# A change to a kernel

A Trainium2 kernel in Tile. Each change is traced through the code before it is run; then its result is given, and at the end why.

## The reference

~~~python
import jax, jax.numpy as jnp
from jax import lax
import numpy as np
D_MODEL = 1024
BATCH = 1
SEQ = 2048
DEPTH = 1
CHUNK = 64
Q_BLOCK = 128
N_HEADS = 8
D_LATENT = D_MODEL // 8
V_HEAD_DIM = 64
ATTN_WIDTH = N_HEADS * V_HEAD_DIM
IDX_HEADS = 8
IDX_DIM = 64
TOPK_MAX = 256
POOL_WINDOWS = (2, 4, 8, 16)
N_POOL_GROUPS = 4
POOL_WIDTH = D_MODEL // 2
POOL_GROUP = POOL_WIDTH // N_POOL_GROUPS
ROPE_THETA = 500000.0
ROPE_FRACTION = 4
D_FF = 11 * D_MODEL // 4
CONV_WIDTH = 3
LN_EPS = 1e-5
ALPHA = (2.0 * DEPTH) ** 0.25
BETA = (8.0 * DEPTH) ** -0.25
PROJ_SIZES = (N_HEADS * D_LATENT,
              D_LATENT,
              IDX_HEADS * IDX_DIM,
              IDX_HEADS,
              IDX_DIM,
              POOL_WIDTH,
              2 * D_MODEL)
PROJ_WIDTH = sum(PROJ_SIZES)
PROJ_SPLITS = tuple(int(v) for v in np.cumsum(PROJ_SIZES)[:-1])
kernel_name = "hybrid_sparse_pool_convffn_deepnorm"
def layer_norm(x, g, b):
    xf = x.astype(jnp.float32)
    mu = jnp.mean(xf, axis=-1, keepdims=True)
    var = jnp.mean(jnp.square(xf - mu), axis=-1, keepdims=True)
    return ((xf - mu) * lax.rsqrt(var + LN_EPS)).astype(x.dtype) * g + b
def rope_cos_sin(positions, dim):
    half = dim // ROPE_FRACTION // 2
    inv_freq = ROPE_THETA ** (-jnp.arange(half, dtype=jnp.float32) / half)
    ang = positions.astype(jnp.float32)[..., None] * inv_freq
    return jnp.cos(ang), jnp.sin(ang)
def apply_partial_rope(x, cos, sin):
    half = cos.shape[-1]
    r = 2 * half
    if x.ndim == 4:
        cos, sin = cos[:, :, None, :], sin[:, :, None, :]
    cos, sin = cos.astype(x.dtype), sin.astype(x.dtype)
    x1, x2 = x[..., :half], x[..., half:r]
    return jnp.concatenate([x1 * cos - x2 * sin, x2 * cos + x1 * sin, x[..., r:]], axis=-1)
def sparse_indexed_attention(q, k_lat, v_lat, q_idx, w_idx, k_idx):
    B, S, H, DL = q.shape
    topk = min(TOPK_MAX, S // 4)
    n_blocks = S // Q_BLOCK
    key_chunk = jnp.arange(S) // CHUNK
    attn_scale = DL ** -0.5
    idx_scale = IDX_DIM ** -0.5
    head_w_scale = IDX_HEADS ** -0.5
    gather = jax.vmap(lambda table, ids: table[ids])
    def one_block(blk):
        start = blk * Q_BLOCK
        qb = lax.dynamic_slice_in_dim(q, start, Q_BLOCK, axis=1)
        qib = lax.dynamic_slice_in_dim(q_idx, start, Q_BLOCK, axis=1)
        wib = lax.dynamic_slice_in_dim(w_idx, start, Q_BLOCK, axis=1)
        q_chunk = (start + jnp.arange(Q_BLOCK)) // CHUNK
        admissible = key_chunk[None, :] <= q_chunk[:, None]
        rel = jax.nn.relu(jnp.einsum('bqhd,bsd->bqhs', qib, k_idx).astype(jnp.float32) * idx_scale)
        idx_score = jnp.einsum('bqh,bqhs->bqs', wib.astype(jnp.float32) * head_w_scale, rel)
        idx_score = jnp.where(admissible[None], idx_score, -jnp.inf)
        _, sel = lax.top_k(idx_score, topk)
        valid = (sel // CHUNK) <= q_chunk[None, :, None]
        k_sel = gather(k_lat, sel)
        v_sel = gather(v_lat, sel)
        s = jnp.einsum('bqhd,bqkd->bqhk', qb, k_sel).astype(jnp.float32) * attn_scale
        s = jnp.where(valid[:, :, None, :], s, -jnp.inf)
        p = jax.nn.softmax(s, axis=-1).astype(v_sel.dtype)
        return jnp.einsum('bqhk,bqkd->bqhd', p, v_sel)
    out = lax.map(one_block, jnp.arange(n_blocks))
    return jnp.transpose(out, (1, 0, 2, 3, 4)).reshape(B, S, H, DL)
def multiscale_pool(u, w_pool, pool_scale):
    B, S, _ = u.shape
    cs = jnp.cumsum(u.astype(jnp.float32), axis=1)
    t = jnp.arange(S)
    means = []
    for g, w in enumerate(POOL_WINDOWS):
        csg = cs[..., g * POOL_GROUP:(g + 1) * POOL_GROUP]
        lagged = jnp.pad(csg, ((0, 0), (w, 0), (0, 0)))[:, :S]
        count = jnp.minimum(t + 1, w).astype(jnp.float32)[None, :, None]
        means.append((csg - lagged) / count)
    pooled = jnp.concatenate(means, axis=-1).astype(u.dtype) - u
    grouped = pooled.reshape(B, S, N_POOL_GROUPS, POOL_GROUP)
    mixed = jnp.einsum('bsgc,gcd->bsgd', grouped, w_pool).reshape(B, S, POOL_WIDTH)
    return mixed * pool_scale
def conv_ffn(x, conv_w, conv_b, w_up, w_down):
    h = x @ w_up
    h = lax.conv_general_dilated(h, conv_w[:, None, :], window_strides=(1,),
                                 padding=[(CONV_WIDTH - 1, 0)],
                                 dimension_numbers=('NWC', 'WIO', 'NWC'),
                                 feature_group_count=2 * D_FF) + conv_b
    gate, val = jnp.split(h, 2, axis=-1)
    return (jax.nn.silu(gate) * val) @ w_down
def setup_inputs(seed: int = 0) -> dict:
    key = jax.random.key(seed)
    ks = jax.random.split(key, 18)
    def nrm(k, shape, scale):
        return jax.random.normal(k, shape, jnp.float32) * scale
    x = nrm(ks[0], (BATCH, SEQ, D_MODEL), 1.0)
    offsets = jax.random.randint(ks[1], (BATCH, 1), 0, 4096, dtype=jnp.int32)
    positions = (offsets + jnp.arange(SEQ, dtype=jnp.int32)[None, :]).astype(jnp.int32)
    return {
        "x": x,
        "positions": positions,
        "w_in": nrm(ks[2], (DEPTH, D_MODEL, PROJ_WIDTH), D_MODEL ** -0.5),
        "w_uv": nrm(ks[3], (DEPTH, N_HEADS, D_LATENT, V_HEAD_DIM), D_LATENT ** -0.5),
        "w_attn_branch": nrm(ks[4], (DEPTH, ATTN_WIDTH, D_MODEL), ATTN_WIDTH ** -0.5),
        "w_pool": nrm(ks[5], (DEPTH, N_POOL_GROUPS, POOL_GROUP, POOL_GROUP), POOL_GROUP ** -0.5),
        "pool_scale": 1.0 + nrm(ks[6], (DEPTH, POOL_WIDTH), 0.1),
        "w_pool_branch": nrm(ks[7], (DEPTH, POOL_WIDTH, D_MODEL), POOL_WIDTH ** -0.5),
        "w_out": nrm(ks[8], (DEPTH, D_MODEL, D_MODEL), BETA * D_MODEL ** -0.5),
        "ln1_g": 1.0 + nrm(ks[9], (DEPTH, D_MODEL), 0.02),
        "ln1_b": nrm(ks[10], (DEPTH, D_MODEL), 0.02),
        "conv_w": nrm(ks[11], (DEPTH, CONV_WIDTH, 2 * D_FF), CONV_WIDTH ** -0.5),
        "conv_b": nrm(ks[12], (DEPTH, 2 * D_FF), 0.01),
        "w_ffn_up": nrm(ks[13], (DEPTH, D_MODEL, 2 * D_FF), D_MODEL ** -0.5),
        "w_ffn_down": nrm(ks[14], (DEPTH, D_FF, D_MODEL), BETA * D_FF ** -0.5),
        "ln2_g": 1.0 + nrm(ks[15], (DEPTH, D_MODEL), 0.02),
        "ln2_b": nrm(ks[16], (DEPTH, D_MODEL), 0.02),
    }
def reference(x, positions, w_in, w_uv, w_attn_branch, w_pool, pool_scale, w_pool_branch,
              w_out, ln1_g, ln1_b, conv_w, conv_b, w_ffn_up, w_ffn_down, ln2_g, ln2_b):
    B, S, _ = x.shape
    cos_q, sin_q = rope_cos_sin(positions, D_LATENT)
    cos_i, sin_i = rope_cos_sin(positions, IDX_DIM)
    for l in range(DEPTH):
        proj = x @ w_in[l]
        q, c_kv, q_idx, w_idx, k_idx, pool_in, gate_logits = jnp.split(proj, PROJ_SPLITS, axis=-1)
        q = apply_partial_rope(q.reshape(B, S, N_HEADS, D_LATENT), cos_q, sin_q)
        k_lat = apply_partial_rope(c_kv, cos_q, sin_q)
        q_idx = apply_partial_rope(q_idx.reshape(B, S, IDX_HEADS, IDX_DIM), cos_i, sin_i)
        k_idx = apply_partial_rope(k_idx, cos_i, sin_i)
        attn = sparse_indexed_attention(q, k_lat, c_kv, q_idx, w_idx, k_idx)
        attn = jnp.einsum('bshd,hde->bshe', attn, w_uv[l]).reshape(B, S, ATTN_WIDTH)
        branch_a = attn @ w_attn_branch[l]
        branch_b = multiscale_pool(pool_in, w_pool[l], pool_scale[l]) @ w_pool_branch[l]
        gate_a, gate_b = jnp.split(jax.nn.sigmoid(gate_logits), 2, axis=-1)
        mixed = (gate_a * branch_a + gate_b * branch_b) @ w_out[l]
        x = layer_norm(ALPHA * x + mixed, ln1_g[l], ln1_b[l])
        ffn = conv_ffn(x, conv_w[l], conv_b[l], w_ffn_up[l], w_ffn_down[l])
        x = layer_norm(ALPHA * x + ffn, ln2_g[l], ln2_b[l])
    return x
_drawn_inputs = setup_inputs
def setup_inputs(seed=0):
    import zlib
    import numpy as np
    out = dict(_drawn_inputs(seed))
    spreads = {}
    factors = {'ln1_g': 2.723, 'ln1_b': 2.801, 'conv_b': 8.0, 'ln2_g': 2.865, 'ln2_b': 2.858}
    for name, (base, spread) in spreads.items():
        noise = np.random.default_rng([zlib.crc32(name.encode()), seed]).standard_normal(out[name].shape)
        drawn = base * np.exp(spread * noise) if base else spread * noise
        out[name] = __import__('jax').numpy.asarray(drawn.astype(out[name].dtype))
    for name, factor in factors.items():
        out[name] = (out[name] * factor).astype(out[name].dtype)
    return out
~~~

## The kernel

This version passes the check below. Parts that the changes do not touch are left out, as marked.

~~~python
import heapq
import math
from contextlib import ExitStack
import concourse.bass as bass
import concourse.tile as tile
from concourse import mybir
from concourse.masks import make_identity
from concourse._compat import with_exitstack
F32 = mybir.dt.float32
F32R = mybir.dt.float32r
BF16 = mybir.dt.bfloat16
F16 = mybir.dt.float16
I32 = mybir.dt.int32
AF = mybir.ActivationFunctionType
OP = mybir.AluOpType
PSUM = bass.MemoryType.PSUM
S, D = 2048, 1024
P = 128
NB = S // P
G = 512
NG = S // G
RB = G // P
# ... lines 23 to 28 left out
HALO = 16
DFF = 2816
NF = DFF // P
EPS = 1e-5
ALPHA = 2.0 ** 0.25
C_Q, C_KV, C_IDX, C_POOL, C_GA, C_GB = 0, 1024, 1024, 1736, 2248, 3272
W_IDX = 712
ROT = 16
# ... lines 37 to 56 left out
P1AT = (2, 2)
P1N = 1
NFIRST = 1
# ... lines 60 to 66 stand in the diff
PIECE = 256
def drain(gen):
    for _ in gen:
# ... lines 70 to 117 left out
class Share:
    def __init__(self, gen, steps, of):
        self.gen, self.rate, self.credit, self.done = gen, steps / of, 0.0, False
    def tick(self):
        self.credit += self.rate
        while self.credit > 0 and not self.done:
            self.credit -= 1
            self.step()
# ... lines 126 to 133 left out
class Weights:
    def __init__(self, k, specs, pool=True, first=False, period=None):
        self.k, self.specs, self.pool, self.first, self.period = k, specs, pool, first, period
        self.raw, self.parts = {}, {}
# ... lines 138 to 153 left out
        for src in kept:
# ... lines 155 to 179 left out
    def get(self, i, ahead=3):
        self.split(i)
        for j in range(1, ahead + 1):
            self.load(i + j)
        self.split(i + 1)
        if self.period and i < self.period and self.period < len(self.specs):
            self.keep(i)
        return self.parts.pop(i)
class Kern:
    def __init__(self, ctx, tc, a, out):
# ... lines 190 to 199 left out
        self.first = self.front.enter_context(tc.tile_pool(name="early", bufs=1))
        self.rowpool = ExitStack()
        ctx.callback(self.rowpool.close)
        self.pre = self.rowpool.enter_context(tc.tile_pool(name="pre", bufs=8))
# ... lines 204 to 213 left out
    def T(self, shape, dt=F32):
        return self.big.tile(shape, dt, tag="s4", name=self._name("b"))
    def raw(self, shape):
        return self.T(shape)
    def M(self, shape, dt=F32):
        return self.mid.tile(shape, dt, tag="s2", name=self._name("m"))
    def C(self, shape, dt=F32, name="c"):
        n = self._name(name)
        return self.const.tile(shape, dt, tag=n, name=n)
    def sml(self, shape, dt=F32, tag="t", bufs=None):
        return self.sm.tile(shape, dt, tag=tag, name=self._name(tag), bufs=bufs)
    def PS1(self, shape=(P, 512), ahead=2):
        while len(self.open) > ahead:
            self.evict_step(self.open[0], True)
        return self.p1.tile(list(shape), F32, tag="p1", name=self._name("p1_"))
    def PS2(self, shape=(P, 1024)):
        return self.p2.tile(list(shape), F32, tag="p2", name=self._name("p2_"))
    def E(self, shape, dt=F32, name="e"):
        n = self._name(name)
        return self.first.tile(shape, dt, tag=n, name=n)
    def R(self, shape, dt=F32):
# ... lines 235 to 237 left out
        return self.rows8.tile(shape, dt, tag="rows", name=self._name("i"))
# ... lines 239 to 246 left out
    def L(self, shape, dt=F32):
        return self.more.tile(shape, dt, tag="more", name=self._name("l"))
# ... lines 249 to 251 left out
    def PS3(self, shape=(P, 2, 512)):
        return self.p3.tile(list(shape), F32, tag="p3", name=self._name("p3_"))
    def DT(self, shape, dt=F32, name="d"):
        n = self._name(name)
        return self.dram.tile(shape, dt, tag=n, name=n)
    def split(self, hi, lo, src, pool=False):
# ... lines 258 to 270 left out
    def split_new(self, src, pool=False):
        hi, lo = self.T(list(src.shape), F32R), self.T(list(src.shape), F32R)
        self.split(hi, lo, src, pool)
        return hi, lo
    def mm3(self, ps, ah, al, bh, bl, first, last, onto=False):
        mm = self.nc.tensor.matmul
        return [mm(ps, ah, bh, start=first, stop=False, skip_group_check=onto),
                mm(ps, ah, bl, start=False, stop=False, skip_group_check=onto),
                mm(ps, al, bh, start=False, stop=last, skip_group_check=onto)]
    def store(self, dst, src):
        self.stores.append((dst, src))
    def after(self, n, f):
        if n == 0:
            f()
        else:
            self.late.append([n, f])
# ... lines 287 to 289 left out
    def when(self, time, f):
# ... lines 291 to 355 left out
        for _ in range(2):
# ... lines 357 to 396 left out
    def setup(self):
# ... lines 398 to 410 left out
        self.d_cv = [self.DT([G, DL], name="cv") for _ in range(NG)]
        self.d_xT = [[self.DT([P, 2, 2, G], name="xT") for _ in range(DC // 2)] for _ in range(NG)]
        self.d_qi = [self.DT([P, IH * ID], name="qi") for _ in range(NB)]
        self.d_kT = [self.DT([P, G], name="kT") for _ in range(NG)]
        self.d_q = [self.DT([P, H, G], name="q") for _ in range(NG)]
        self.d_gm = [self.DT([P, DC, 2, G], name="gm") for _ in range(NG)]
        self.d_msk = [self.DT([P, P * (b + 1)], BF16, name="msk") for b in range(NB)]
        self.d_at = [self.DT([P, 4, G], name="at") for _ in range(NG)]
# ... lines 419 to 425 stand in the diff
            v = w[:, c0:c0 + n].rearrange("(k p) c -> p k c", p=P)
            return [v[:, 0:4], v[:, 4:8]]
        wpb = self.a["w_pool_branch"][0].rearrange("(k p) c -> p k c", p=P)
        specs = []
        self.wi = Weights(self, [cols(C_IDX, 256), cols(C_IDX + 256, 256), cols(C_IDX + 512, 200)], pool=False,
                          first=True)
        def block(c0):
            return [w[:, c0:c0 + P].rearrange("(k p) c -> p k c", p=P)]
        for g in range(NG):
# ... lines 435 to 439 left out
        self.nab = len(specs) // NG
        self.ab = Weights(self, specs, period=self.nab)
    def load_x(self, g, pairs=range(DC // 2)):
        for c in pairs:
            t = self.T([P, 2, G])
# ... lines 445 to 447 left out
        for _ in range(n):
# ... lines 449 to 467 left out
    def proj_t(self, ps, w, pairs=range(DC // 2)):
        (wh, wl), = w
# ... lines 470 to 475 left out
    def proj_r(self, ps, w, rb, n, pairs=range(DC // 2)):
        r = slice(rb * P, (rb + 1) * P)
        for dc in (2 * c + i for c in pairs for i in range(2)):
            xh, xl = self.xt[dc // 2]
            wh, wl = w[dc // 4]
# ... lines 481 to 503 left out
    def proj_index(self, g, done):
        nc = self.nc
        if g < 2:
            rows = [self.pre.tile([P, 704], F32, tag="pre", name=self._name("pre")) for _ in range(RB)]
        else:
            rows = [self.T([P, 704]) for _ in range(RB)]
        self.rows[g] = rows
# ... lines 511 to 554 left out
    def finish_index(self, g):
        nc = self.nc
        rows = self.rows.pop(g)
        krs, kds = self.M([P, RB, DL]), self.M([P, RB, 2, ID])
        for rb in range(RB):
# ... lines 560 to 580 left out
        for rb in range(RB):
# ... lines 582 to 594 left out
        base = g * self.nab + 4
# ... lines 596 to 617 left out
        g, c, rows = self.qpend.pop(0)
# ... lines 619 to 629 left out
        base = g * self.nab
# ... lines 631 to 654 left out
        st = {"cur": u, "s": 1}
# ... lines 656 to 658 left out
        def add():
            cur, s = st["cur"], st["s"]
            nxt = self.T([P, HALO + G])
            lo = HALO - (win - 2 * s)
            nc.gpsimd.tensor_tensor(nxt[:, lo:], cur[:, lo:], cur[:, lo - s:HALO + G - s], op=OP.add)
            st["cur"], st["s"] = nxt, 2 * s
# ... lines 665 to 692 left out
        ps = self.PS1()
# ... lines 694 to 702 left out
        base = g * self.nab + 8
# ... lines 704 to 778 left out
        ps = self.PS2([P, IH, P])
# ... lines 780 to 784 left out
        hi = self.T(list(ps.shape), F32R)
        nc.scalar.activation(hi, ps, AF.Copy)
        yield self.clocks.act
        lo = self.T(list(ps.shape), F32R)
        nc.vector.tensor_tensor(lo, ps, hi.bitcast(F32), op=OP.subtract)
# ... lines 790 to 809 left out
            def add(rl):
                if h == 0:
                    nc.vector.tensor_scalar(row[:, lo:hi], rl, wsc, None, op0=OP.mult)
                else:
                    nc.vector.scalar_tensor_tensor(row[:, lo:hi], rl, wsc, row[:, lo:hi], op0=OP.mult, op1=OP.add)
                left[0] -= 1
# ... lines 816 to 856 left out
        for half in sets:
# ... lines 858 to 917 left out
        last = self.sml([P, 4], I32, tag="F", bufs=10)
# ... lines 919 to 931 left out
        for k, half in enumerate((sets[0], [b for one in sets[1:] for b in one])):
# ... lines 933 to 1006 left out
        g, rb = divmod(b, RB)
# ... lines 1008 to 1021 left out
    def scores(self, b, hf):
# ... lines 1023 to 1035 left out
        st = self.unit[(b, hf)] = {"p": [], "sum": self.sml([P, 4, 2], tag="ssum", bufs=10), "np": npc}
# ... lines 1037 to 1070 left out
    def values(self, b, hf):
        nc = self.nc
        st = self.unit.pop((b, hf))
        acc = []
# ... lines 1075 to 1093 left out
        def tail(oh, ol, r):
# ... lines 1095 to 1105 left out
            at = self.M([P, 2, 2, P])
# ... lines 1107 to 1126 left out
    def attention_start(self):
# ... lines 1128 to 1130 left out
        for b, _ in units:
            self.ends.append(self.ends[-1] + b + 1)
        self.spos, self.sdone = 0.0, False
        def chain():
            for b, hf in units:
                for part in self.scores(b, hf):
                    yield part * (b + 1)
        self.schain = chain()
    def ahead(self, tpos):
        t = tpos + LEAD
# ... lines 1141 to 1145 left out
        else:
            part = (t - self.ends[u]) / (self.ends[u + 1] - self.ends[u])
            target = self.ends[u + 1] + part * (self.ends[u + 2] - self.ends[u + 1])
        self.scores_to(target)
    def scores_to(self, target):
        while not self.sdone and self.spos < target - 1e-6:
            step = next(self.schain, None)
            if step is None:
                self.sdone = True
            else:
# ... lines 1156 to 1161 stand in the diff
            if u + 1 == len(self.units):
                self.wab = [self.mix_load("w_attn_branch", k, True) for k in range(4)]
# ... lines 1164 to 1169 stand in the diff
    def load_norm(self, g, b):
        t = []
        for n in (g, b):
            v = self.T([P, D])
            self.nc.sync.dma_start(v, self.a[n].partition_broadcast(P).rearrange("p o d -> p (o d)"))
            t.append(v)
        return t
    def moments(self, y):
        nc = self.nc
        st = self.sml([P, 2, nc.vector.BN_STATS_DIM], tag="bn")
        for i in range(2):
            nc.vector.bn_stats(st[:, i], y[:, i * 512:(i + 1) * 512])
        mv = self.sml([P, nc.vector.BN_AGGR_DIM], tag="mv")
        nc.vector.bn_aggr(mv, st)
        return mv
    def layer_norm(self, y, gb):
# ... lines 1186 to 1190 left out
        nc.vector.scalar_tensor_tensor(y, y, mv[:, 0:1], gb[0], op0=OP.subtract, op1=OP.mult)
        nc.vector.scalar_tensor_tensor(y, y, r, gb[1], op0=OP.mult, op1=OP.add)
# ... lines 1193 to 1203 left out
    def mix_load_half(self, n, pool):
        c, kk = divmod(n, DC // 2)
        t = self.T([P, 2, 512])
        src = self.a["w_out"][0].rearrange("(k p) c -> p k c", p=P)
        self.nc.sync.dma_start(t, src[:, 2 * kk:2 * kk + 2, c * 512:(c + 1) * 512])
        hi, lo = ((self.T if c else self.L)([P, 2, 512], F32R) for _ in range(2))
        self.split(hi, lo, t, pool)
        return hi, lo
    def transpose_x1(self, b, y):
        ps = self.PS3([P, DC, P]) if self.p3 else self.PS2([P, DC, P])
        for dc in range(DC):
            self.nc.tensor.transpose(ps[:, dc], y[:, dc * P:(dc + 1) * P], self.ident)
        t = (self.T if b // RB + 1 == NG else self.L)([P, DC, P])
        self.nc.scalar.activation(t, ps, AF.Copy)
        rb = b % RB
        self.nc.scalar.dma_start(self.d_x1T[b // 8][:, b // RB % 2, :, rb * P:(rb + 1) * P], t)
        self.nc.scalar.dma_start(self.d_x1[b], y)
    def combine_x(self, hf):
        nc = self.nc
        for k in range(4):
            u, v = self.T([P, 2, G]), self.T([P, 2, G])
            nc.sync.dma_start(u, self.d_x1T[hf][:, :, k])
            nc.sync.dma_start(v, self.d_x1T[hf][:, :, k + 4])
            yield
            b11, b12, b21, b22 = u[:, 0], u[:, 1], v[:, 0], v[:, 1]
            nc.vector.tensor_tensor(b11, b12, b11, op=OP.subtract)
            nc.vector.tensor_tensor(b12, b22, b12, op=OP.subtract)
            nc.vector.tensor_tensor(b22, b22, b11, op=OP.subtract)
# ... lines 1232 to 1237 stand in the diff
        def load_at(g):
            t = [self.L([P, 2, G]) for _ in range(2)]
            for i in range(2):
# ... lines 1241 to 1243 left out
        def load_gm(n):
            if n < NG * DC:
                gm = [self.M([P, G]) for _ in range(2)]
                for i, t in enumerate(gm):
# ... lines 1248 to 1253 left out
        for g in range(NG):
            at = [self.split_new(t) for t in nxt]
            mixed = []
            for dc in range(DC):
                load_gm(g * DC + dc + 2)
                gm = gms.pop(0)
                ps = self.PS1()
                cs = slice(dc * P, (dc + 1) * P)
                for k in range(4):
                    wh, wl = self.wab[k]
# ... lines 1264 to 1268 left out
                mx = self.T([P, 2, G], F32R)
# ... lines 1270 to 1274 left out
            if g == 0:
                gb = self.load_norm("ln1_g", "ln1_b")
            ys = []
            for rb in range(RB):
                y = self.T([P, D])
                b = g * RB + rb
                nc.sync.dma_start(y, self.a["x"][0, b * P:(b + 1) * P, :])
                ys.append(y)
            beside = None
            if g + 1 < NG:
                nxt = load_at(g + 1)
                order = [(rb, c) for rb in range(RB) for c in range(2)]
                if g == 2:
                    beside = Share(self.combine_x(0), 8, 8)
# ... lines 1289 to 1295 stand in the diff
                ps = self.PS1()
                for dc in range(DC):
                    wh, wl = self.wo[c * 4 + dc // 2]
                    self.mm3(ps, mixed[dc][:, 0, r], mixed[dc][:, 1, r], wh[:, dc % 2], wl[:, dc % 2],
                             dc == 0, dc == DC - 1)
                nc.vector.scalar_tensor_tensor(ys[rb][:, cs], ys[rb][:, cs], ALPHA, ps, op0=OP.mult, op1=OP.add)
                if c:
                    b = g * RB + rb
                    self.layer_norm(ys[rb], gb)
                    self.after(5 if rb > 1 and g + 1 == NG else 3 if rb + 1 < RB else 4, lambda b=b, y=ys[rb]: self.transpose_x1(b, y))
                if beside:
                    beside.tick()
# ... lines 1308 to 1310 left out
    def up_load(self, q):
        if q >= 2 * NF or q in self.uraw:
            return
        j, part = divmod(q % NF, 2)
        c0 = part * DFF + 2 * j * P
        up = self.a["w_ffn_up"][0].rearrange("(k p) c -> p k c", p=P)
# ... lines 1317 to 1340 left out
    def x_load(self, hf, p):
        src = {0: self.d_x1T[hf][:, 0, :4], 4: self.d_x1T[hf][:, 0, 4:], 6: self.d_x1T[hf][:, 1, 4:],
# ... lines 1343 to 1348 left out
    def x_split(self, hf, p):
        nc = self.nc
        out = self.xs[hf, p] = []
        for lo in self.xraw1.pop((hf, p)):
            hi = self.T([P, 2, G], F32R)
# ... lines 1354 to 1356 left out
    def ffn_ahead(self):
        nc = self.nc
        rows = self.M([2 * NF, 4, P])
# ... lines 1360 to 1370 left out
    def at(self, time, f, *args):
        self.plan.append((time, len(self.plan), f, args))
    def emit(self, until):
        while self.plan and self.plan[0][0] < until:
            _, _, f, args = self.plan.pop(0)
            f(*args)
    def norm_stages(self, y, gb, act, dst):
        nc = self.nc
        mu, v, r, t = (self.sml([P, 1], tag=x, bufs=6) for x in ("nm", "nv", "nr", "nt"))
        if act:
            s, q = (self.sml([P, 1], tag=x) for x in ("ls", "lq"))
            junk = self.M([P, D], BF16)
            nc.scalar.activation(junk, y, AF.Copy, accum_out=s)
            nc.vector.tensor_scalar(mu, s, -1.0 / D, None, op0=OP.mult)
            yield
            junk = self.M([P, D], BF16)
            nc.scalar.activation(junk, y, AF.Square, bias=mu, accum_out=q)
            nc.vector.tensor_scalar(v, q, 1.0 / D, EPS, op0=OP.mult, op1=OP.add)
        else:
            mv = self.moments(y)
            nc.vector.tensor_scalar(v, mv[:, 1:2], EPS, None, op0=OP.add)
            nc.vector.tensor_scalar(mu, mv[:, 0:1], -1.0, None, op0=OP.mult)
        yield
        nc.gpsimd.tensor_tensor(r, v, self.mhalf, op=OP.pow)
        nc.vector.scalar_tensor_tensor(y, y, mu, gb[0], op0=OP.add, op1=OP.mult)
        nc.vector.scalar_tensor_tensor(t, r, v, r, op0=OP.mult, op1=OP.mult)
        nc.vector.tensor_scalar(t, t, -0.5, 1.5, op0=OP.mult, op1=OP.add)
        nc.vector.tensor_tensor(r, r, t, op=OP.mult)
# ... lines 1399 to 1418 stand in the diff
            for name in hi:
                at(t + hi[name], self.up_hi, q, name)
                at(t + lo[name], self.up_lo, q, name)
            for p in range(NSTEP):
                at(t + p * STEP, self.up_product, q, p)
            for p, when in ((0, 1.0), (1, 2.0), (2, 3.15), (3, 4.0), (5, 6.0), (6, 7.18)):
                at(t + when * STEP + 0.01, self.up_post, q, p)
            for i, when in ((1, 17.0), (0, 20.2)):
                at(t + when, self.conv_first, q, i)
            for i, when in ((1, 18.2), (0, 21.5)):
                at(t + when, self.conv_second, q, i)
            for i, when in ((1, 20.2), (0, 22.8)):
                at(t + when, self.conv_third, q, i)
            for i, when in ((1, 22.4), (0, 24.2)):
                at(t + when, self.silu, q, i)
# ... lines 1434 to 1460 stand in the diff
        w = self.uparts.pop((q, ("A11", "S2", "S3", "S1", "A12", "A22", "S4")[p]))
        made = self.made[q, p] = []
        for k in range(4):
            xh, xl = self.xs[hf, p][k // 2]
            made += self.mm3(dst, w[0][:, k], w[1][:, k], xh[:, k % 2], xl[:, k % 2], p < 4 and k == 0, k == 3, p > 3)
    def up_post(self, q, p):
        nc = self.nc
        f0, f1 = self.quads[q]
        if p == 0:
            u2 = self.u2[q] = self.M([P, 512])
            nc.scalar.activation(u2, f0[:, 0], AF.Copy)
            return
        u2 = self.u2[q]
        if p == 1:
            self.apart(nc.vector.tensor_tensor(u2, f1[:, 1], u2, op=OP.add), q, 2)
        elif p == 2:
            u3 = self.u3[q] = self.M([P, 512])
            nc.vector.tensor_tensor(u3, f1[:, 0], u2, op=OP.add)
        elif p == 3:
            self.apart(nc.vector.tensor_tensor(f1[:, 1], f0[:, 1], self.u3[q], op=OP.add), q, 4)
# ... lines 1481 to 1486 left out
    def conv_of(self, q, i):
        hf, r = divmod(q, NF)
        n = r % 2 * NF + r // 2 * 2 + i
        return hf, n, self.quads[q][i].rearrange("p q r -> p (q r)")
    def conv_first(self, q, i):
        nc, cw = self.nc, self.cw
        hf, n, v = self.conv_of(q, i)
# ... lines 1494 to 1500 left out
    def conv_second(self, q, i):
        hf, n, v = self.conv_of(q, i)
# ... lines 1503 to 1505 left out
    def conv_third(self, q, i):
        hf, n, v = self.conv_of(q, i)
# ... lines 1508 to 1511 left out
    def silu(self, q, i):
# ... lines 1513 to 1517 left out
        for c in range(2):
            nc.scalar.activation(g[:, c:c + 1], a[:, c:c + 1], AF.Copy, scale=g[:, c:c + 1])
    def gated(self, q, i):
        hf, n, v = self.conv_of(q, i)
# ... lines 1522 to 1528 stand in the diff
        nc.vector.tensor_tensor(he[:, :, 0], hl[:, :, 1], cw[:, 1], op=OP.mult)
# ... lines 1530 to 1643 stand in the diff
        nc.vector.tensor_scalar(v, mv[:, 1:2], EPS, None, op0=OP.add)
        nc.gpsimd.tensor_tensor(r, v, self.mhalf, op=OP.pow)
        for c in cs:
            nc.vector.scalar_tensor_tensor(y[:, c], y[:, c], mv[:, 0:1], gb[0][:, c], op0=OP.subtract, op1=OP.mult)
# ... lines 1648 to 1656 stand in the diff
                yield WAIT
            yield from self.index_scores(g)
        blocks = [b for g in groups for b in range(g * RB, (g + 1) * RB) if b >= 2]
        yield from self.select(blocks)
    def run(self):
        self.qpend, self.rows, self.wi_parts, self.keyed, self.selected = [], {}, [], -1, 1
        self.early, self.xr, self.xraw = {}, {}, {}
        self.qraw, self.qs, self.unit, self.avq, self.tails = {}, {}, {}, [], []
        self.pair, self.spill = {}, []
# ... lines 1666 to 1671 stand in the diff
        self.psc = self.M([4, P])
        self.nc.sync.dma_start(self.psc, self.a["pool_scale"].rearrange("o (g p) -> (o g) p", p=P))
        self.setup()
        self.wi.raw[0] = [self.wi.load_one(0, 0)]
        self.load_x(0, range(1, 2))
        self.wi.raw[0].append(self.wi.load_one(0, 1))
# ... lines 1678 to 1684 left out
        for g in range(NG):
            self.run_to_end(self.proj_index(g, done))
            while self.spill:
                self.store(*self.spill.pop(0))
            done = self.finish_index(g)
        self.load_parts(0, range(NFIRST, DC // 2))
        with self.tc.manual_schedule():
            for g in range(NG):
# ... lines 1693 to 1731 left out
~~~

## The check

Each version is built for the chip and then run in the instruction-level simulator with its race detector on. The run must end, and the outputs must be finite and agree with the reference within bounds. A version can fail by a data race, a semaphore race, a deadlock, NaN or inf, wrong values, a read of memory that it has not written, or a refusal by the build. The simulator fills memory that was never written with NaN and refuses most reads of bytes that still belong to an earlier tile. Tile gives a tile its slot at its first write; tiles of one tag take their slots in the order in which the code first writes them, while other ready work may be reordered; a deadlock over slots is found when the kernel is built.

## Change 1, to the kernel above

~~~diff
--- before.py
+++ after.py
@@ -60,7 +60,7 @@
 NSTEP = 7
 STEP = 2.72
 PERIOD = NSTEP * STEP
-LASTF = 6
+DSTEPS = 7 * (DFF // P // 2)
 FINE = "fine"
 WAIT = "wait"
 SCAN = 2.2
@@ -419,7 +419,9 @@
         self.d_x1 = [self.DT([P, D], name="x1") for _ in range(NB)]
         self.d_x1T = [self.DT([P, 2, DC, G], name="x1T") for _ in range(2)]
         self.d_c = [self.DT([P, 4, 4, G], name="xc") for _ in range(2)]
-        self.d_h = [[self.DT([P, 1024], name="h") for _ in range(NF)] for _ in range(2)]
+        self.d_h = [[self.DT([P, 2, 512], name="h") for _ in range(NF)] for _ in range(2)]
+        self.d_hs = [[self.DT([P, 3, 512], name="hs") for _ in range(NF // 2)] for _ in range(2)]
+        self.d_wt = [self.DT([P, 4, 512], name="wt") for _ in range(NF // 2)]
         self.I = {}
         w = self.a["w_in"][0]
         def cols(c0, n):
@@ -1156,6 +1158,7 @@
                 self.spos += step
     def attention(self):
         tpos = 0
+        sums = self.combine_w()
         for u, (b, hf) in enumerate(self.units):
             self.ahead(tpos)
             self.scores_to(self.ends[u + 1])
@@ -1164,6 +1167,8 @@
             for _ in self.values(b, hf):
                 tpos += 1
                 self.ahead(tpos)
+                if tpos > 24 and tpos % 4 == 0:
+                    next(sums, None)
                 yield
         while self.avq or self.tails:
             self.advance(0)
@@ -1232,6 +1237,25 @@
             nc.vector.tensor_tensor(b21, b21, b22, op=OP.subtract)
             self.store(self.d_c[hf][:, 0:2, k], u)
             self.store(self.d_c[hf][:, 2:4, k], v)
+            yield
+    def combine_w(self):
+        nc = self.nc
+        w = self.a["w_ffn_down"][0]
+        for j in range(NF // 2):
+            b11, b12, b21, b22 = t = [self.M([P, 512]) for _ in range(4)]
+            for i, o in enumerate(t):
+                r = (2 * j + i // 2) * P
+                nc.sync.dma_start(o, w[r:r + P, i % 2 * 512:(i % 2 + 1) * 512])
+            yield
+            yield
+            nc.gpsimd.tensor_tensor(b11, b12, b11, op=OP.subtract)
+            nc.gpsimd.tensor_tensor(b12, b22, b12, op=OP.subtract)
+            yield
+            nc.gpsimd.tensor_tensor(b22, b22, b11, op=OP.subtract)
+            nc.gpsimd.tensor_tensor(b21, b21, b22, op=OP.subtract)
+            yield
+            for i, o in enumerate(t):
+                self.store(self.d_wt[j][:, i], o)
             yield
     def mix_out(self):
         nc = self.nc
@@ -1289,7 +1313,7 @@
             else:
                 order = [(rb, c) for c in range(2) for rb in range(RB)]
                 beside = Share(self.ffn_ahead(), 8, 8)
-                self.plan_up()
+                self.plan_ffn()
             for rb, c in order:
                 r = slice(rb * P, (rb + 1) * P)
                 cs = slice(c * 512, (c + 1) * 512)
@@ -1399,20 +1423,33 @@
         nc.vector.scalar_tensor_tensor(y, y, r, gb[1], op0=OP.mult, op1=OP.add)
         self.store(dst, y)
     def ffn(self):
-        yield from self.up()
-        yield from self.down()
-    def plan_up(self):
-        at = self.at
+        with self.tc.manual_schedule():
+            for n in range(2 * (NF * NSTEP + DSTEPS) + 8):
+                self.emit((n + 1) * STEP - 0.001)
+                yield STEP
+            self.emit(1e9)
+        for _ in range(3):
+            yield 0
+        self.last_rows()
+    def plan_ffn(self):
         self.ab, self.quads, self.u2, self.u3 = {}, {}, {}, {}
         self.hl = self.C([P, 2 * NF, 2], name="hl")
         self.he = self.C([P, 2 * NF, 2], name="he")
+        half = NF * PERIOD + DSTEPS * STEP
+        for hf in range(2):
+            self.plan_up(hf, hf * half)
+            self.plan_down(hf, hf * half + NF * PERIOD)
+        self.plan.sort()
+    def plan_up(self, hf, base):
+        at = self.at
         lo = {"A11": -5.4, "S2": -2.8, "S3": -1.5, "S1": -0.2, "A12": 2.4, "A22": 3.7, "S4": 5.0}
         hi = {"A11": -7.5, "S2": -5.3, "S1": -4.6, "S3": -2.7, "A12": 0.1, "A22": 0.6, "S4": 3.4}
-        for q in range(2 * NF):
-            t = q * PERIOD
+        for r in range(NF):
+            q = hf * NF + r
+            t = base + r * PERIOD
             if q == 0:
                 at(-42, self.up_load, 0)
-            at(max(t - 27, -20), self.up_load, q)
+            at(max(t - 27, base - 20 if hf == 0 else t - 27), self.up_load, q)
             for when, *args in ((-8.0, "S1", "A21", "A22", OP.add), (-6.7, "S2", "S1", "A11", OP.subtract),
                                 (-4.1, "S3", "A11", "A21", OP.subtract), (1.1, "S4", "A12", "S2", OP.subtract)):
                 at(t + when, self.up_sum, q, *args)
@@ -1434,27 +1471,25 @@
             if q % 2:
                 for i, when in ((1, 25.2), (0, 26.4)):
                     at(t + when, self.gated, q, i)
-        for p, (a, b) in enumerate(((-38, -24), (-21, -14), (-18, -9), (-16, -4), (-0.6, 6.5), (-0.4, 9), (-0.2, 11.5))):
-            at(a, self.x_load, 0, p)
-            at(b, self.x_split, 0, p)
-        t = (NF - 1) * PERIOD
-        for p in range(NSTEP):
-            at(t + p * STEP - (3 if p == 0 else 0.1), self.x_load, 1, p)
-            at(t + (p + 1) * STEP + 7, self.x_split, 1, p)
-        at(NF * PERIOD + 11.7, self.halos)
-        self.combining = self.combine_x(1)
-        for n in range(8):
-            at((n // 2 + 4) * 2 * PERIOD + (12 if n % 2 else 0), next, self.combining)
-        t = 2 * NF * PERIOD
-        for n in range(3):
-            at(t - 16 + n, self.down_load, n)
-        for n in range(2):
-            at(t - 11 + 4 * n, self.down_split, n)
-        self.plan.sort()
+                for n, when in ((0, 27.8), (1, 31.2)):
+                    at(t + when, self.hidden_sums, q, n)
+                    at(t + when + 2.8, self.hidden_store, q, n)
+        if hf == 0:
+            rows = ((-38, -24), (-21, -14), (-18, -9), (-16, -4), (-0.6, 6.5), (-0.4, 9), (-0.2, 11.5))
+        else:
+            rows = ((-74, -62), (-62, -50), (-50, -38), (-38, -26), (-24, -12), (-2.6, 5.5), (-0.2, 9.5))
+        for p, (a, b) in enumerate(rows):
+            at(base + a, self.x_load, hf, p)
+            at(base + b, self.x_split, hf, p)
+        if hf == 0:
+            at(base + NF * PERIOD + 40, self.halos)
+            self.combining = self.combine_x(1)
+            for n in range(8):
+                at((n // 2 + 4) * 2 * PERIOD + (12 if n % 2 else 0), next, self.combining)
     def up_product(self, q, p):
         hf = q // NF
         if p == 0:
-            new = self.PS3 if q % 2 else self.PS2
+            new = self.PS3 if q % 2 != hf else self.PS2
             self.quads[q] = [new([P, 2, 512]) for _ in range(2)]
         f0, f1 = self.quads[q]
         dst = (f0[:, 0], f1[:, 1], f1[:, 0], f0[:, 1], f0[:, 0], f1[:, 0], f0[:, 1])[p]
@@ -1522,7 +1557,27 @@
         g = self.ab.pop((q - 1, i))
         del self.ab[q, i]
         self.nc.vector.tensor_tensor(g[:, 2:], v[:, :1022], g[:, 2:], op=OP.mult)
-        self.after(1, lambda: self.store(self.d_h[hf][q % NF // 2 * 2 + i], g))
+        self.hidden[i] = g
+    def hidden_sums(self, q, n):
+        nc = self.nc
+        (a11, a21), (a12, a22) = ((g[:, :512], g[:, 512:]) for g in self.hidden)
+        if n == 0:
+            s1, s2 = self.hsum = [self.M([P, 512]) for _ in range(2)]
+            nc.vector.tensor_tensor(s1, a21, a22, op=OP.add)
+            nc.vector.tensor_tensor(a21, a11, a21, op=OP.subtract)
+        else:
+            s1, s2 = self.hsum
+            s4 = self.M([P, 512])
+            self.hsum.append(s4)
+            nc.vector.tensor_tensor(s2, s1, a11, op=OP.subtract)
+            nc.vector.tensor_tensor(s4, a12, s2, op=OP.subtract)
+    def hidden_store(self, q, n):
+        hf, j = q // NF, q % NF // 2
+        store = self.nc.sync.dma_start
+        store(self.d_h[hf][2 * j + n].rearrange("p a r -> p (a r)"), self.hidden[n])
+        if n:
+            for i, t in enumerate(self.hsum):
+                store(self.d_hs[hf][j][:, i], t)
     def halos(self):
         nc, hl, he, cw = self.nc, self.hl, self.he, self.cw
         t = self.sml([P, 2 * NF], tag="he", bufs=1)
@@ -1530,114 +1585,136 @@
         nc.vector.tensor_tensor(t, hl[:, :, 0], cw[:, 0], op=OP.mult)
         nc.vector.tensor_tensor(he[:, :, 0], he[:, :, 0], t, op=OP.add)
         nc.vector.tensor_tensor(he[:, :, 1], hl[:, :, 1], cw[:, 0], op=OP.mult)
-    def up(self):
-        with self.tc.manual_schedule():
-            for n in range(2 * NF * NSTEP + 4):
-                self.emit((n + 1) * STEP - 0.001)
-                yield STEP
-            self.emit(1e9)
-            for _ in range(3):
-                yield 0
-    def down_load(self, i):
-        if i in self.draw or i >= NG * NF:
-            return
-        g, f = divmod(i, NF)
-        w, h = self.T([P, D]), self.T([P, 2, G], F32R)
-        self.nc.sync.dma_start(w, self.a["w_ffn_down"][0][f * P:(f + 1) * P, :])
-        self.nc.sync.dma_start(h[:, 1].bitcast(F32), self.d_h[g // 2][f][:, g % 2 * G:(g % 2 + 1) * G])
-        self.draw[i] = w, h
-    def down_split(self, i):
-        if i >= NG * NF:
-            return
-        nc = self.nc
-        w, h = self.draw[i]
-        self.dparts[i] = self.split_new_mixed(w), h
-        nc.scalar.activation(h[:, 0], h[:, 1].bitcast(F32), AF.Copy)
-        nc.vector.tensor_tensor(h[:, 1], h[:, 1].bitcast(F32), h[:, 0].bitcast(F32), op=OP.subtract)
-    def split_new_mixed(self, src):
-        hi, lo = self.T(list(src.shape), F32R), self.T(list(src.shape), F32R)
-        self.nc.scalar.activation(hi, src, AF.Copy)
-        self.nc.gpsimd.tensor_tensor(lo, src, hi.bitcast(F32), op=OP.subtract)
-        return hi, lo
-    def down(self):
-        nc = self.nc
-        gb = self.load_norm("ln2_g", "ln2_b")
-        norming = []
-        def tick():
-            for gen in list(norming):
-                if next(gen, "end") == "end":
-                    norming.remove(gen)
-        def out_rows(g, rb):
-            b = g * RB + rb
-            return self.out[0, b * P:(b + 1) * P, :]
-        def product(i, rb, c, first, last):
-            (wh, wl), h = self.dparts[i]
-            r, cs = slice(rb * P, (rb + 1) * P), slice(c * 512, (c + 1) * 512)
-            self.mm3(acc[rb][:, c], h[:, 0, r], h[:, 1, r], wh[:, cs], wl[:, cs], first, last)
-        def load_rows(g):
-            ys = []
-            for rb in range(RB):
-                y = self.T([P, D])
-                nc.sync.dma_start(y, self.d_x1[g * RB + rb])
-                ys.append(y)
-            return ys
-        def add(y, ps):
-            nc.vector.scalar_tensor_tensor(y, y, ALPHA, ps, op0=OP.mult, op1=OP.add)
-        def finish(g, rb, act):
-            y = ys[rb]
-            add(y, acc[rb].rearrange("p q r -> p (q r)"))
-            norming.append(self.norm_stages(y, gb, act, out_rows(g, rb)))
-        for g in range(NG):
-            acc = [self.PS2([P, 2, 512]) for _ in range(2)] + [self.PS3([P, 2, 512]) for _ in range(2)]
-            last = LASTF if g + 1 == NG else 0
-            head = 2 if g == 0 else 0
-            for f in range(NF - last):
-                i = g * NF + f
-                self.down_load(i + 3)
-                self.down_split(i + 2)
-                if f < head:
-                    if f == 0:
-                        yield 2.7
-                        continue
-                    for rbs in ((0, 1), (2, 3)):
-                        for n in range(head):
-                            for rb in rbs:
-                                for c in range(2):
-                                    product(g * NF + n, rb, c, n == 0, False)
-                else:
-                    for rb in range(RB):
-                        for c in range(2):
-                            product(i, rb, c, f == 0, f == NF - 1)
-                if f == NF - 3 - last:
-                    ys = load_rows(g)
-                if f:
-                    tick()
-                yield 5.4
-            if not last:
-                for rb in range(RB):
-                    finish(g, rb, True)
-        for f in range(NF - last, NF):
-            i = g * NF + f
-            self.down_load(i + 3)
-            self.down_split(i + 2)
-        yield 0
-        for rb in range(RB - 1):
-            for f in range(NF - last, NF):
-                for c in range(2):
-                    product(g * NF + f, rb, c, False, f == NF - 1)
-            finish(g, rb, False)
-            for _ in range(3):
-                tick()
-            yield 8.1
-        yield 0
-        y, ps = ys[RB - 1], acc[RB - 1]
+    def plan_down(self, hf, base):
+        at, J = self.at, NF // 2
+        D = J * STEP
+        for s in range(DSTEPS):
+            need = base + s * STEP
+            t = need - (24.0 * max(0, s - J) / (6 * J) if hf else 0)
+            at(t - 13.6, self.down_load, hf, s)
+            at(t - 7.0, self.down_hi, hf, s, 1)
+            at(t - 6.3, self.down_hi, hf, s, 0)
+            at(t - 6.2, self.down_lo, hf, s, 1)
+            at(t - 5.5, self.down_lo, hf, s, 0)
+            if hf == 0 or s < 6 * J:
+                at(need, self.down_product, hf, s, range(4))
+        for rp in range(4):
+            at(base + D + 0.2 + rp * 1.2, self.down_post, hf, 1, rp)
+            for k in (2, 3, 4):
+                at(base + k * D + 0.2 + rp * 2.1, self.down_post, hf, k, rp)
+            for n, k in enumerate((5, 7, 8, 9)):
+                at(base + 5 * D + 0.2 + (2 * rp + n // 2) * 2.72 + n % 2 * 1.3, self.down_post, hf, k, rp)
+            t = base + 6 * D + 0.2 + rp * 4.0
+            at(t, self.down_post, hf, 6, rp)
+            self.plan_norm(t + 0.9, hf, 4 + rp, rp % 2 == 0)
+        at(base + 2 * D - 2, self.down_rows, hf, 0)
+        at(base + 4 * D - 2, self.down_rows, hf, 1)
+        at(base + 5 * D - 2, self.down_norm)
+        if hf == 0:
+            for rp in range(4):
+                t = base + 7 * D + 0.2 + rp * 3.0
+                at(t, self.down_post, hf, 10, rp)
+                self.plan_norm(t + 0.9, hf, rp, rp % 2 == 0)
+        else:
+            part = 3 * 0.2267
+            for n, rp in enumerate((0, 2, 1, 3)):
+                t = base + 6 * D + n * J * part
+                for j in range(J):
+                    if rp < 3:
+                        at(t + j * part, self.down_product, hf, 6 * J + j, (rp,))
+                if rp < 3:
+                    t += J * part + 0.7
+                    at(t, self.down_post, hf, 10, rp)
+                    self.plan_norm(t + 0.9, hf, rp, False)
+    def plan_norm(self, t, hf, rb, act):
+        def stage():
+            if (hf, rb) not in self.norming:
+                b = 8 * hf + rb
+                self.norming[hf, rb] = self.norm_stages(self.ys[rb], self.gb, act, self.out[0, b * P:(b + 1) * P, :])
+            next(self.norming[hf, rb], None)
+        for n in range(3 if act else 2):
+            self.at(t + n * 2.4, stage)
+    def down_load(self, hf, s):
+        k, j = divmod(s, NF // 2)
+        h0, h1, hs = self.d_h[hf][2 * j], self.d_h[hf][2 * j + 1], self.d_hs[hf][j]
+        a = (h0[:, 0], hs[:, 1], h1[:, 0], h0[:, 1], hs[:, 0], h1[:, 1], hs[:, 2])[k]
+        w0, w1 = (self.a["w_ffn_down"][0][(2 * j + i) * P:(2 * j + i + 1) * P] for i in range(2))
+        wt = self.d_wt[j]
+        b = (w0[:, :512], wt[:, 3], w1[:, :512], wt[:, 1], wt[:, 0], wt[:, 2], w1[:, 512:])[k]
+        h, w, raw = self.T([P, 2, 512], F32R), self.T([P, 2, 512], F32R), self.M([P, 512])
+        self.nc.sync.dma_start(raw, b)
+        self.nc.sync.dma_start(h[:, 1].bitcast(F32), a)
+        self.draw[hf, s] = raw
+        self.dparts[hf, s] = h, w
+    def down_hi(self, hf, s, of):
+        h, w = self.dparts[hf, s]
+        src = self.draw[hf, s] if of else h[:, 1].bitcast(F32)
+        self.nc.scalar.activation((h, w)[of][:, 0], src, AF.Copy)
+    def down_lo(self, hf, s, of):
+        h, w = self.dparts[hf, s]
+        if of:
+            self.nc.gpsimd.tensor_tensor(w[:, 1], self.draw.pop((hf, s)), w[:, 0].bitcast(F32), op=OP.subtract)
+        else:
+            self.nc.vector.tensor_tensor(h[:, 1], h[:, 1].bitcast(F32), h[:, 0].bitcast(F32), op=OP.subtract)
+    def down_product(self, hf, s, rps):
+        k, j = divmod(s, NF // 2)
+        if j == 0 and k not in (2, 6):
+            new = self.PS3 if (k in (0, 4)) == (hf == 1) else self.PS2
+            self.acc[k] = [new([P, 2, 512]) for _ in range(2)]
+        m = self.acc[{2: 0, 6: 4}.get(k, k)]
+        h, w = self.dparts[hf, s]
+        for rp in rps:
+            r = slice(rp * P, (rp + 1) * P)
+            self.mm3(m[rp // 2][:, rp % 2], h[:, 0, r], h[:, 1, r], w[:, 0], w[:, 1],
+                     j == 0 and k not in (2, 6), j == NF // 2 - 1, k in (2, 6))
+    def down_rows(self, hf, n):
+        for rb in range(4 * n, 4 * n + 4):
+            y = self.ys[rb] = self.L([P, D])
+            self.nc.sync.dma_start(y, self.d_x1[8 * hf + rb])
+    def down_norm(self):
+        self.gb = self.load_norm("ln2_g", "ln2_b")
+    def down_post(self, hf, k, rp):
+        nc = self.nc
+        m = {n: t[rp // 2][:, rp % 2] for n, t in self.acc.items()}
+        c1, c2 = slice(0, 512), slice(512, 1024)
+        def onto(y, x):
+            nc.vector.scalar_tensor_tensor(y, y, ALPHA, x, op0=OP.mult, op1=OP.add)
+        def add(out, a, b):
+            nc.vector.tensor_tensor(out, a, b, op=OP.add)
+        if k in (1, 4) and rp % 2 == 0:
+            self.du[k, rp // 2] = self.L([P, 2, 512])
+        u2 = self.du[1, rp // 2][:, rp % 2]
+        u3 = self.du[4, rp // 2][:, rp % 2] if k > 3 else None
+        if k == 1:
+            nc.scalar.activation(u2, m[0], AF.Copy)
+        elif k == 2:
+            add(u2, m[1], u2)
+        elif k == 3:
+            onto(self.ys[rp][:, c1], m[0])
+        elif k == 4:
+            add(u3, m[3], u2)
+        elif k == 5:
+            onto(self.ys[4 + rp][:, c2], m[4])
+        elif k == 6:
+            add(self.ys[4 + rp][:, c1], m[5], self.ys[4 + rp][:, c1])
+        elif k == 7:
+            add(self.ys[4 + rp][:, c2], self.ys[4 + rp][:, c2], u3)
+        elif k == 8:
+            onto(self.ys[rp][:, c2], u2)
+        elif k == 9:
+            onto(self.ys[4 + rp][:, c1], u3)
+        else:
+            add(self.ys[rp][:, c2], m[4], self.ys[rp][:, c2])
+    def last_rows(self):
+        nc, rb, gb = self.nc, 3, self.gb
+        y, ps = self.ys[rb], self.acc[4][1][:, 1]
         st = self.sml([P, 2, nc.vector.BN_STATS_DIM], tag="bn")
         cs = [slice(c * 512, (c + 1) * 512) for c in range(2)]
-        for c in range(2):
-            for f in range(NF - last, NF):
-                product(g * NF + f, RB - 1, c, False, f == NF - 1)
-            add(y[:, cs[c]], ps[:, c])
-            nc.vector.bn_stats(st[:, c], y[:, cs[c]])
+        nc.vector.bn_stats(st[:, 0], y[:, cs[0]])
+        for j in range(NF // 2):
+            self.down_product(1, 6 * (NF // 2) + j, (rb,))
+        nc.vector.tensor_tensor(y[:, cs[1]], ps, y[:, cs[1]], op=OP.add)
+        nc.vector.bn_stats(st[:, 1], y[:, cs[1]])
         mv = self.sml([P, nc.vector.BN_AGGR_DIM], tag="mv")
         nc.vector.bn_aggr(mv, st)
         v, r, t = (self.sml([P, 1], tag=x) for x in ("lv", "lr", "lt"))
@@ -1648,9 +1725,10 @@
         nc.vector.scalar_tensor_tensor(t, r, v, r, op0=OP.mult, op1=OP.mult)
         nc.vector.tensor_scalar(t, t, -0.5, 1.5, op0=OP.mult, op1=OP.add)
         nc.vector.tensor_tensor(r, r, t, op=OP.mult)
+        b = 8 + rb
         for c in cs:
             nc.vector.scalar_tensor_tensor(y[:, c], y[:, c], r, gb[1][:, c], op0=OP.mult, op1=OP.add)
-            nc.sync.dma_start(out_rows(g, RB - 1)[:, c], y[:, c])
+            nc.sync.dma_start(self.out[0, b * P:(b + 1) * P, c], y[:, c])
     def scores_and_selection(self, groups):
         for g in groups:
             while self.keyed < g:
@@ -1666,6 +1744,7 @@
         self.held, self.qparts, self.asked, self.pressing = [], {}, set(), False
         self.uraw, self.usum, self.uparts, self.xraw1, self.xs = {}, {}, {}, {}, {}
         self.draw, self.dparts, self.p3, self.plan, self.made = {}, {}, None, [], {}
+        self.hidden, self.acc, self.ys, self.du, self.norming = [None, None], {}, {}, {}, {}
         self.load_x(0, range(1))
         self.posi = self.M([NB, P], I32)
         self.nc.sync.dma_start(self.posi, self.a["positions"].rearrange("o (b p) -> (o b) p", p=P))
~~~

### Trace

1. Hunks in order.
- `LASTF` becomes `DSTEPS = 7*11 = 77`.
- DRAM: `d_h` becomes [P,2,512]; `d_hs` (3x512) and `d_wt` (4x512) are new.
- `attention` advances `combine_w`, which uses four M tiles per pair on tag s2 and GpSimd.
- `plan_ffn`, `plan_up(hf, base)` and `plan_down` replace the serial up/down order.
- `up_product` swaps PS2/PS3 by `hf`.
- `gated` keeps `hidden`; `hidden_sums` and `hidden_store` are new.
- The seven-product down phase uses T, M and L tiles and two-bank PSUM tiles.
- `last_rows` finishes block 11; `run` initialises the dictionaries.

2. Is the weight algebra right? `b11 = b12 - b11` gives T1, and `b12 = b22 - b12` gives T3. `b22 = b22 - b11` gives T2, and `b21 = b21 - b22` gives -T4. The order `t = [b11, b12, b21, b22]` puts T1, T3, -T4, T2 at `wt[0..3]`. Each in-place subtraction reads values not yet overwritten. All four operands are SBUF, which GpSimd may access.

3. Hidden sums: `(a11, a21), (a12, a22)` come from `hidden[0]` and `hidden[1]`. Stage 0 makes S1 = a21+a22 and then overwrites a21 with S3 = a11-a21. Stage 1 makes S2 = S1-a11 and S4 = a12-S2. S1 precedes the overwrite. `hidden_store` puts (a11,S3) in `d_h[2j]`, (a12,a22) in `d_h[2j+1]`, and S1,S2,S4 in `d_hs`.

4. Products by `k`: 0 is a11·b11; 1 is S2·T2; 2 is a12·b21 onto acc 0; 3 is S3·T3; 4 is S1·T1; 5 is -a22·T4; 6 is S4·b22 onto acc 4.
Posts: u2 = P1, then += S2T2; `k == 3` gives row 1, column 1 as P1+P2. u3 = S3T3+u2. Posts 5 and 7 give the lower right as P5+u3; 8 and 10 give the upper right as u2+P5+P3; 9 and 6 give the lower left as u3-a22T4. This is the full product. ALPHA scales each y half exactly once, in posts 3, 5, 8 and 9.

5. Could the copied partial sums be taken too late? D = 11·2.72 = 29.92. Post 1 of acc 0 runs at D+0.2 to D+3.8, and `k = 2` starts at 2D. Post 5 of acc 4 ends by 5D+0.2+6·2.72 = 5D+16.52, before 6D. For `k` 0 and 4 `start` is true at j=0 in each bank; for 2 and 6 it is false. The Trainium skill's PSUM page says a matmul without first_mm adds where the bit is set and that VectorE and ScalarE accesses do not change bits. Each `m[rp // 2][:, rp % 2]` is one 2 KiB bank, so no other group's start clears it. The accumulation stands.

6. PSUM rotation. Half 0: q=20 is PS2, q=21 is PS3; then k0 PS2, k1 PS3, k3 PS3, k4 PS2, k5 PS3. q=21 is read until its `gated` at base-19.04+26.4 = base+7.36, and k1 starts at base+29.92. k3 needs acc 1, whose post 2 ends by 2D+6.5. k4 needs acc 0, released by post 3 by 3D+6.5. k5 needs acc 3, released by 4D+6.5.
Half 1: q=22 has 22%2=0 != 1, so PS3. acc 5 has its last post at 6D+12.2, before 7D. q=23 takes PS2 at 7D+19.04; post 10 of acc 4 ends at 7D+9.2. q=42 is PS3 and q=43 PS2; k0 then takes PS3. No cycle shows over these tiles.

7. DRAM write before read: the last pair of a half is q=21, stored at t+30.6 and t+34.0, which is base+11.56 and base+14.96. The first read of `d_h[20]` is s=10: 27.2-13.6 = base+13.6, after 11.56. `d_hs` of j=10 is read at s=21: 57.12-13.6 = 43.5, less 3.6 of advance in half 1. The earliest `d_h[21]` read is s=32, far later. All follow their writes in program order.

8. Does `combine_w` finish? It has five yields per j, so its last stores run on the 55th call. With `units` taken as sixteen blocks by two halves and `b + 1` steps each, tpos reaches 272; calls fall at 28, 32, ..., 272, which is 62. The lines forming `units` and the yields of `values` are left out; the stores are enough under that count. Flushing `stores` is also left out.

9. Down operands: `down_load` at -13.6 writes raw M and h[:,1]. `down_hi` of 1 at -7.0 first writes w[:,0]; `down_lo` of 1 at -6.2 writes w[:,1] and pops raw. h[:,0] comes at -6.3 and h[:,1] is reduced at -5.5. Every part precedes the product. F32R operand shapes are [P,128] and [P,512], with output [P,512] in one bank.

10. Half 1's tail: products 66 to 76 run by row block from 6D = 179.5. For s=76 the load advance is 24, so its last split is at 206.7-24-5.5 = 177.2. Parts are ready, and 22 T tiles are held. Order 0,2,1 makes the next product avoid the PSUM tile just finished. Block 3's eleven products are only in `last_rows`; `acc[4][1][:,1]` is its bank, and its c2 already holds ALPHA·x+u2 from post 8. The statistics of both halves follow their last adds. Output row is b=8+3=11.

11. Norm stages: with `act` there are two yields and three calls; without, one yield and two calls. Each generator reaches `store`. `down_norm` at 5D-2 precedes the first norm at 6D+1.1. Rows load at 2D-2 and 4D-2, before posts at 3D and 5D.

12. Second-half x: base is 22·19.04+77·2.72 = 628.3. `combine_x(1)` needs eight calls and its last is at 278.6; `x_load` starts at 554. Splits for p=5 and p=6 at 5.5 and 9.5 precede products at 13.6 and 16.3. `halos` at down base+40 follows the last first-half convolution and precedes the second half.

13. Slots: L needs eight rows and four sums, 12 tiles of 4 KiB; x of half 1 needs 28 T tiles in all, of which about 18 are live beside some 12 down tiles and two norm rows. The counts of tags `s4`, `s2` and `more` are left out, so no total can be formed. Releases shown above all come before the dependent new tile in the plan.

14. No printed line breaks order, shape or algebra. The riskiest new access is the read of `d_h[20]` at base+13.6, closed by `at(t + when + 2.8, self.hidden_store, q, n)` at base+11.56. The remaining risk is a slot deadlock in unprinted pool sizes, mainly in tag s2 during attention and tag s4 at the half boundary. The forecast is a pass.

Verdict before the run: it passes the check (chance of passing: 76 in 100).

### Result

The version passed the check.

## Why change 1 passed

A near version produced NaN or inf:

~~~text
NonfiniteError: h141_246 has 65536 nan elements, 100%
~~~

From that version to this one:

~~~diff
--- before.py
+++ after.py
@@ -1591,5 +1591,5 @@
         for s in range(DSTEPS):
             need = base + s * STEP
-            t = need - (24.0 * s / DSTEPS if hf else 0)
+            t = need - (24.0 * max(0, s - J) / (6 * J) if hf else 0)
             at(t - 13.6, self.down_load, hf, s)
             at(t - 7.0, self.down_hi, hf, s, 1)
~~~

The deciding place is the reload of the last hidden pair as the down phase starts. Let base be that phase's start. For `r = 21`, t is base − 19.04, so `at(t + when + 2.8, self.hidden_store, q, n)` with `when` 27.8 falls at base + 11.56. It writes `d_h[hf][20]`. `down_load` for s = 10 reads `h0[:, 0]` of that tile. In half 1 `24.0 * max(0, s - J) / (6 * J)` is 0 for s = 10, so the load falls at 27.2 − 13.6 = base + 13.6, which is 2.04 after the store. `emit` follows the sorted plan, so the store is written first and Tile orders the read after it.

The near version advanced every load of half 1 by `24.0 * s / DSTEPS`. At s = 10 that is 3.12, putting the load at base + 10.48, before the store. Tile then sees no writer, and the read meets NaN fill. The message's 65536 elements are 128 × 512, the shape of `h0[:, 0]`, all NaN. The prefix `h` is the name given to `d_h`, so the tile is likely `d_h[1][20]`. Half 0 has no advance in either version.

The rule that decides it, a read must follow its write in emission order and unwritten bytes are NaN, comes from the code and the check.

On a chip. No chip run of this version is shown, and a pass in the simulator leaves that open.

The trace in hindsight. Step 7 decided it: 11.56 against 13.6 for `d_h[20]` is exactly the margin the near version lost.

Step 10 is false in "the load advance is 24" for s = 76: 24 × 65/66 is 23.64, so its last split falls at 177.58, not 177.2. That is still before 6D = 179.52.

Step 2 is false in "Each in-place subtraction reads values not yet overwritten": the third subtraction reads `b11` and the fourth reads `b22` after they were overwritten with T1 and T2. T2 = b22 - T1 and -T4 = b21 - T2 need exactly those new values, so the algebra of that step still holds.

Steps 8 and 13 rested on left-out lines: how `units` is formed, what `values` yields, how stores are flushed, and the pool sizes. The pass settles for the simulator that `d_wt` was written in time and that the slots sufficed.

To carry over. When loads are moved earlier in a time-sorted plan, compute for each loaded buffer the planned time of its last store and of its first load, in every half, since Tile orders a read only after writes emitted before it.
